# A change to a kernel

A Trainium2 kernel in raw Bass. Each change is traced through the code before it is run; then its result is given, and at the end why.

## The inputs

From the reference program:

~~~python
D_MODEL = 1024
BATCH = 1
SEQ = 256
DEPTH = 2
SGU_CHUNK = 128
SGU_GROUPS = 4
SGU_WIDTH = 512
SGU_GROUP_W = SGU_WIDTH // SGU_GROUPS
SSM_WIDTH = 512
SSM_GROUP = 16
SSM_GROUPS = SSM_WIDTH // SSM_GROUP
SSM_STATE = 64
DT_MIN = 0.001
DT_MAX = 0.1
ATT_HEADS = 8
HEAD_DIM = 64
ATT_WIDTH = ATT_HEADS * HEAD_DIM
MOBA_BLOCK = 256
MOBA_TOPK = 3
Q_CHUNK = 128
N_BRANCH = 3
IN_COLS = 2 * SGU_WIDTH + SSM_WIDTH + 3 * ATT_WIDTH + N_BRANCH * D_MODEL
D_FF = -(-8 * D_MODEL // (3 * 256)) * 256
DN_ALPHA = (2 * DEPTH) ** 0.25
DN_BETA = (8 * DEPTH) ** -0.25
LN_EPS = 1e-5
NEG_INF = -1e30
DEPTH_2 = 1
CTX_LEN = 256
GRID_W = 64
H_M = 8
D_HM = 64
W_M = H_M * D_HM
H_R = 8
D_HR = 64
W_R = H_R * D_HR
MIX_W = W_M + W_R
W_LORA = 64
A_LORA = 64
G_LORA = 128
CONV_K = 3
CONV_CH = 2 * W_M + 3 * W_R
SECTION_WIDTHS = (W_M, W_M, W_R, W_R, W_R, W_M, W_M, 4 * H_M, W_LORA, W_LORA, A_LORA, G_LORA)
IN_COLS_2 = sum(SECTION_WIDTHS)
CHUNK = 64
N_GROUPS = 4
E_PER_GROUP = 8
def setup_inputs(seed=0):
    out = dict(first_inputs(seed))
    for name, value in second_inputs(seed + 1).items():
        if name != "x":
            out[name + "_2"] = value
    return out
def setup_inputs(seed=0):
    import zlib
    import numpy as np
    out = dict(_drawn_inputs(seed))
    spreads = {}
    factors = {'sgu_ln_g': 5.478,
     'sgu_ln_b': 7.02,
     'sgu_b': 4.491,
     'ssm_lambda_re': 64.0,
     'ssm_lambda_im': 28.896,
     'ssm_log_dt': 27.24,
     'ssm_b_re': 37.44,
     'ssm_b_im': 35.856,
     'ssm_c_re': 23.56,
     'ssm_c_im': 30.296,
     'glu_b': 25.149,
     'm_bias_i_2': 3.523,
     'm_norm_w_2': 3.095,
     'r_kk_2': 35.754,
     'r_ka_2': 3.331,
     'r_norm_w_2': 3.056,
     'r_norm_b_2': 14.485,
     'ln2_b_2': 2.823,
     'rt_g_b_2': 4.578,
     'rt_e_b_2': 12.711}
    for name, (base, spread) in spreads.items():
        noise = np.random.default_rng([zlib.crc32(name.encode()), seed]).standard_normal(out[name].shape)
        drawn = base * np.exp(spread * noise) if base else spread * noise
        out[name] = jnp.asarray(drawn.astype(out[name].dtype))
    for name, factor in factors.items():
        out[name] = (out[name] * factor).astype(out[name].dtype)
    return out
~~~

## The kernel

This version passes the check below. Parts that the changes do not touch are left out, as marked.

~~~python
import math
from contextlib import ExitStack
import numpy as np
import concourse.bass as bass
from concourse import mybir
ALU = mybir.AluOpType
ACT = mybir.ActivationFunctionType
AX_X = mybir.AxisListType.X
F32 = mybir.dt.float32
P = 128
D = 1024
DC = D // P
T = 256
TT = T // P
DEPTH = 2
BANK = 512
BANKS = 8
# ... lines 18 to 20 left out
HEADS = 8
HD = 64
# ... lines 23 to 27 left out
TWO_PI = 6.283185
MAGIC = 1.5 * 2.0 ** 23
# ... lines 30 to 44 left out
    return units + [None] * (-len(units) % SLOTS)
def layer_groups():
# ... lines 47 to 67 stand in the diff
        keys += [("br", x, i) for i in range(4)]
    keys += [("mo", tt, hf) for tt in range(TT) for hf in range(2)]
# ... lines 70 to 74 left out
def layer_closes():
    closes = {("ssm", 1): ("w_in", 2), ("v", 1): ("w_in", 1), ("u", 1): ("w_in", 0), ("q", 1): ("w_in", 3),
              ("k", 1): ("w_in", 4), ("av", 1): ("w_in", 5), ("glu", 1): ("glu_w", 0), ("br", 0, 3): ("w_a", 0),
              ("br", 1, 3): ("w_b", 0), ("br", 2, 3): ("w_c", 0)}
    closes |= {("gate", 2 * c + 1): ("w_in", 6 + c) for c in range(6)}
# ... lines 80 to 85 stand in the diff
        self.name, self.times, self.groups, self.units, self.closes = name, times, groups, units, closes
class Tickets:
    def __init__(self, phases, pick, n, counted=lambda ph, key: 1):
        self.at, base = {}, [0] * n
        for ph in phases:
            per = [0] * n
            keys = pick(ph)
            assert n == BANKS or ph.times == 1 or len(keys) % n == 0
            here = {}
            for i, key in enumerate(keys):
# ... lines 96 to 102 left out
    def value(self, key, it, ago=0):
# ... lines 104 to 106 left out
class Chain:
    def __init__(self, sem, base=0, it=0, per=0):
        self.sem, self.base, self.it, self.per, self.n = sem, base, it, per, 0
    def count(self):
        self.n += 1
        return self.it * self.per + (self.base + self.n)
    def end(self, times=1):
        assert times == 1 or self.per == self.n, f"a run of the body has {self.n} steps"
        return self.base + times * self.n
class Kit:
    def __init__(self, nc, ctx, phases, events):
# ... lines 118 to 128 left out
        sem = lambda name: ctx.enter_context(nc.semaphore(name))
        self.bank_filled = [sem(f"bank{b}_filled") for b in range(BANKS)]
        self.bank_drained = [sem(f"bank{b}_drained") for b in range(BANKS)]
# ... lines 132 to 135 left out
        self.sem = {name: sem(name) for name in events}
        self.psum = ctx.enter_context(nc.psum_tensor("psum", [P, BANKS, BANK], F32))
        self.slot = ctx.enter_context(nc.sbuf_tensor("ring", [P, SLOTS, SLOT], F32))
    def bank(self, key):
        return self.psum[:, self.banks.at[key][0], :]
    def full(self, key):
        return self.used_up(self.closes[key]) if key in self.closes else self.bank_filled[self.banks.at[key][0]]
    def full_count(self, key, it=0, ago=0):
        if key in self.closes:
            return self.ring.value(self.closes[key], it, ago)[1] + 1
        return self.fills.value(key, it, ago)[1]
    def empty(self, key):
        return self.bank_drained[self.banks.at[key][0]]
    def empty_count(self, key, it=0):
        return self.banks.value(key, it)[1]
    def drained_count(self, key, it=0, ago=0):
        return self.banks.value(key, it, ago)[1] + 1
    def used_up(self, key):
        return self.slot_used[self.ring.at[key][0]]
    def free_count(self, key, it=0):
# ... lines 156 to 158 left out
    def landed_count(self, key, it=0):
        _, first, per = self.landings.at[key]
# ... lines 161 to 165 left out
    def count(self, name, it=0, n=None):
        unit = 16 if name.startswith("dma_") else 1
        n = self.per[name] if n is None else n
        return it * (self.per[name] * unit) + n * unit
LAYER_EVENTS = dict(
    params_free=1, dma_params=29, dma_ln=4, x_in=4, dt_row=1, ssm_dt=1, ssm_angle=1, ssm_trig=1, ssm_bbar=1,
    angle=8, cos_sin=8, scanned=8, h_ready=8, y_gelu=4, glu_out=1,
# ... lines 173 to 175 left out
def layer_sync(sp, K, A):
    with sp.Fori(0, DEPTH) as l:
# ... lines 178 to 182 left out
        def load_in(c):
            sp.wait_ge(K.used_up(("w_in", c)), K.free_count(("w_in", c), l))
            sp.sem_inc(K.sync_steps, 1)
# ... lines 186 to 190 left out
        sp.sem_inc(K.sync_steps, 1)
# ... lines 192 to 210 left out
        for kind, c in list(filter(None, layer_units()))[2:]:
            if kind == "w_in":
                load_in(c)
            elif kind in src:
                sp.wait_ge(K.used_up((kind, c)), K.free_count((kind, c), l))
                sp.sem_inc(K.sync_steps, 1)
                weights = rows(src[kind])
                sp.dma_start(K.slot_like((kind, c), weights), weights).then_inc(K.landed((kind, c)), 16)
            elif kind == "w_out":
                if c == 0:
                    sp.wait_ge(K.empty(("y", 3)), K.drained_count(("y", 3), l))
                    sp.sem_inc(K.sync_steps, 1)
# ... lines 223 to 225 left out
                sp.sem_inc(K.sync_steps, 1)
                weights = rows(A["w_out"])[:, :, c * BANK:(c + 1) * BANK]
                sp.dma_start(K.slot_like((kind, c), weights), weights).then_inc(K.landed((kind, c)), 16)
            elif kind == "w13":
                sp.wait_ge(K.used_up((kind, c)), K.free_count((kind, c), l))
                sp.sem_inc(K.sync_steps, 1)
# ... lines 232 to 234 left out
            else:
                sp.wait_ge(K.used_up((kind, c)), K.free_count((kind, c), l))
                sp.sem_inc(K.sync_steps, 1)
                weights = rows(A["ffn_w2"])[:, c * W2_ROWS:min((c + 1) * W2_ROWS, FC), :]
                sp.dma_start(K.slot_like((kind, c), weights), weights).then_inc(K.landed((kind, c)), 16)
def layer_tensor(pe, K):
# ... lines 241 to 244 left out
    with pe.Fori(0, DEPTH) as l:
# ... lines 246 to 266 left out
        def tokens(name, unit, tiles=range(TT)):
            pe.wait_ge(K.landed(("w_in", unit)), K.landed_count(("w_in", unit), l))
            w = K.weights(("w_in", unit), DC, BANK)
            for tt in tiles:
                pe.wait_ge(K.empty((name, tt)), K.empty_count((name, tt), l))
                bank = K.bank((name, tt))
# ... lines 273 to 282 stand in the diff
            turned("xT", tt)
            tokens("v", 1, [tt])
        project("ssm", 2)
        pe.wait_ge(K.sem["dma_params"], K.count("dma_params", l))
        pe.wait_ge(K.empty(("vec", 0)), K.empty_count(("vec", 0), l))
        bank = K.bank(("vec", 0))
# ... lines 289 to 292 left out
        bank = K.bank(("wT", 0))
# ... lines 294 to 296 left out
        for i, nat in enumerate((K.c_nat_re, K.c_nat_im)):
# ... lines 298 to 302 left out
        project("u", 0)
        pe.wait_ge(K.sem["ssm_bbar"], K.count("ssm_bbar", l))
        for i, nat in enumerate((K.bbar_re, K.bbar_im)):
            pe.wait_ge(K.empty(("BT", i)), K.empty_count(("BT", i), l))
            bank = K.bank(("BT", i))
# ... lines 308 to 314 stand in the diff
                for i in range(2):
                    pe.wait_ge(K.empty(("BT", i)), K.drained_count(("BT", i), l))
                    pe.wait_ge(K.empty(("ssm", i)), K.drained_count(("ssm", i), l))
            for j in range(2):
                pe.wait_ge(K.empty(("bu", n, j)), K.empty_count(("bu", n, j), l))
            for i, w in enumerate((K.bT_re, K.bT_im)):
                for j in range(2):
                    rows = slice(32 * (j0 + j), 32 * (j0 + j) + 32)
                    ins = pe.matmul(pairs(K.bank(("bu", n, j)))[:, i, :], w[rows, b * P:(b + 1) * P], K.zssm[rows, b, :],
                                    start=True, stop=True)
                    if i == 1:
                        ins.then_inc(K.full(("bu", n, j)), 1)
        def state_outputs(b):
# ... lines 328 to 332 left out
            for half in range(2):
                pe.wait_ge(K.sem["h_ready"], K.count("h_ready", l, 2 * b + half + 1))
                for j in range(2):
# ... lines 336 to 345 stand in the diff
        for i in range(2):
            pe.wait_ge(K.empty(("mix", i)), K.empty_count(("mix", i), l))
            bank = pairs(K.bank(("mix", i)))
            bias = K.sgu_bias[0:1, 2 * i * P:(2 * i + 2) * P].rearrange("o (j t) -> o j t", j=2)
            pe.matmul(bank.rearrange("p j (a t) -> p j a t", a=TT), K.ones[0:1, 0:P],
                      bias.unsqueeze(2).broadcast_to([1, 2, TT, P]), start=True, stop=False)
# ... lines 352 to 357 left out
        def attend_scores(h):
# ... lines 359 to 362 left out
            pe.sem_inc(K.tensor_steps, 1)
# ... lines 364 to 369 left out
            for i, (bank, rows) in enumerate(two):
# ... lines 371 to 379 left out
        def attend_out(hp):
            pe.wait_ge(K.empty(("o", hp)), K.empty_count(("o", hp), l))
            bank = K.bank(("o", hp))
            for h in (2 * hp, 2 * hp + 1):
                pe.wait_ge(K.empty(("pT", h)), K.drained_count(("pT", h), l))
                if h == 0:
                    for i in range(TT):
                        pe.wait_ge(K.empty(("av", i)), K.drained_count(("av", i), l))
                    pe.sem_inc(K.tensor_steps, 1)
                out = bank[(h % 2) * HD:(h % 2) * HD + HD, 0:T]
                pe.matmul(out, K.av[:, 0, h * HD:(h + 1) * HD], K.probT[:, h % 2, 0:T], start=True, stop=False)
                ins = pe.matmul(out[:, P:T], K.av[:, 1, h * HD:(h + 1) * HD], K.probT[:, h % 2, T:T + P], start=False, stop=True)
            ins.then_inc(K.full(("o", hp)), 1)
# ... lines 393 to 395 left out
            channels(("gate",), n, w, K.xT, j0=2 * (n % 2))
# ... lines 397 to 412 stand in the diff
            for i in range(4):
# ... lines 414 to 417 left out
        attend_values(HEADS - 1)
# ... lines 419 to 423 left out
        attend_out(HEADS // 2 - 1)
        pe.wait_ge(K.empty(("o", HEADS // 2 - 1)), K.drained_count(("o", HEADS // 2 - 1), l))
# ... lines 426 to 429 left out
        pe.sem_inc(K.sem["params_free"], 1)
# ... lines 431 to 440 left out
        def up(c, tokens=slice(0, T), first=True, last=True):
            both = K.weights(("w13", c), 2 * DC, FFN_COLS)
            for i, name in enumerate(("f1", "f3")):
# ... lines 444 to 462 left out
        for key in banks:
# ... lines 464 to 487 left out
def layer_scalar(act, K):
    with act.Fori(0, DEPTH) as l:
        def drain(key, dst, fn=ACT.Copy, src=lambda bank: bank, **kw):
# ... lines 491 to 500 left out
        for i in range(2):
            drain(("ssm", i), K.zssm[:, 2 * i:2 * i + 2, :], src=pairs)
# ... lines 503 to 507 left out
        drain(("CT", 1), K.cT_im, src=blocks, scale=-1.0)
        act.wait_ge(K.sem["ssm_angle"], K.count("ssm_angle", l))
# ... lines 510 to 535 stand in the diff
            drain(("av", tt), K.av[:, tt, :])
        def turned(n):
# ... lines 538 to 540 left out
        for n in range(HEADS):
# ... lines 542 to 544 left out
            act.activation(K.prob[:, n % 2, 0:P], K.score[:, n % 2, 0:P], ACT.Exp, bias=K.negmax[:, n % 2, 0:1],
                           scale=HD ** -0.5, accum_out=K.rowsum[:, n % 2, 0:1])
# ... lines 547 to 560 stand in the diff
        K.link_act.end(DEPTH)
        turned(HEADS - 1)
        act.wait_ge(K.sem["y_gelu"], K.count("y_gelu", l))
        for i in range(2):
            act.wait_ge(K.full(("glu", i)), K.full_count(("glu", i), l))
            bank = pairs(K.bank(("glu", i)))
            for j in range(2):
                c = 2 * i + j
                ins = act.activation(K.zssm[:, c, :], bank[:, j, :], ACT.Sigmoid, bias=K.vec[:, 96 + WC + c:97 + WC + c])
            ins.then_inc(K.empty(("glu", i)), 1)
        attended(HEADS // 2 - 1)
# ... lines 572 to 582 left out
def layer_gpsimd(pool, K):
    with pool.Fori(0, DEPTH) as l:
        link = Chain(K.pool_done, 0, l, POOL_LINKS)
        pool.wait_ge(K.sem["dma_params"], K.count("dma_params", l))
        pool.sem_inc(link.sem, 1)
        link.count()
# ... lines 589 to 626 stand in the diff
            pool.wait_ge(link.sem, link.count())
# ... lines 628 to 635 stand in the diff
    with dve.Fori(0, DEPTH) as l:
        link = Chain(K.dve_done, 0, l, 0)
        link.per = K.dve_links
        V, sv = K.vec, K.sv
        tt_op, ts_op = dve.tensor_tensor, dve.tensor_scalar
# ... lines 641 to 644 left out
        dve.tensor_copy(V, K.bank(("vec", 0))[:, 0:P]).then_inc(K.empty(("vec", 0)), 1)
        dve.wait_ge(K.empty(("vec", 0)), K.drained_count(("vec", 0), l))
        re, im = V[:, 0:ST], V[:, 32:32 + ST]
# ... lines 648 to 654 left out
        ts_op(sv[:, 7, :], sv[:, 2, :], MAGIC, -MAGIC, ALU.add, ALU.add).then_inc(link.sem, 1)
        dve.wait_ge(link.sem, link.count())
        tt_op(sv[:, 3, :], sv[:, 2, :], sv[:, 7, :], ALU.subtract).then_inc(link.sem, 1)
# ... lines 658 to 660 left out
        ts_op(sv[:, 7, :], sv[:, 4, :], MAGIC, -MAGIC, ALU.add, ALU.add).then_inc(link.sem, 1)
        dve.wait_ge(link.sem, link.count())
        tt_op(sv[:, 4, :], sv[:, 4, :], sv[:, 7, :], ALU.subtract).then_inc(K.sem["ssm_angle"], 1)
# ... lines 664 to 690 left out
        tt_op(sv[:, 9, :], sv[:, 9, :], sv[:, 10, :], ALU.subtract).then_inc(link.sem, 1)
# ... lines 692 to 695 left out
        tmp = K.dve_tmp[:, 0, :].rearrange("p (t h) -> p t h", h=32)
# ... lines 697 to 700 left out
        tt_op(K.bbar_re, K.bbar_re, tmp, ALU.subtract).then_inc(link.sem, 1)
# ... lines 702 to 707 left out
        def stats(src, mv, st, n):
# ... lines 709 to 711 left out
            dve.sem_inc(link.sem, 1)
# ... lines 713 to 716 left out
            dve.wait_ge(K.empty(("v", tt)), K.drained_count(("v", tt), l))
            stats(K.v_ln[:, tt, :], K.v_mv[:, tt, :], K.bn, 1)
# ... lines 719 to 725 stand in the diff
            b_re, b_im = both[:, :, 0:T], both[:, :, T:2 * T]
            c, s = (split(a, 2) for a in (c, s))
            t = t.rearrange("p a (j t) -> p a j t", j=2)
            tt_op(t[:, 0, :], b_re, c, ALU.mult).then_inc(link.sem, 1)
            dve.wait_ge(link.sem, link.count())
            tt_op(t[:, 1, :], b_im, s, ALU.mult).then_inc(link.sem, 1)
            dve.wait_ge(link.sem, link.count())
            tt_op(t[:, 3, :], b_re, s, ALU.mult).then_inc(K.empty(("bu", n, 0)), 1)
            tt_op(t[:, 2, :], b_im, c, ALU.mult).then_inc(K.empty(("bu", n, 1)), 1)
            tt_op(t[:, 0, :], t[:, 0, :], t[:, 1, :], ALU.add).then_inc(link.sem, 1)
            dve.wait_ge(link.sem, link.count())
            for i in range(2):
                dve.wait_ge(K.empty(("bu", n, i)), K.drained_count(("bu", n, i), l))
            tt_op(t[:, 2, :], t[:, 2, :], t[:, 3, :], ALU.subtract).then_inc(link.sem, 1)
            dve.wait_ge(link.sem, link.count())
            if n >= 2:
                dve.wait_ge(K.sem["h_ready"], K.count("h_ready", l, n - 1))
            for j in range(2):
                r = K.decay[:, 2 * n + j:2 * n + j + 1].broadcast_to([P, T])
                cols = slice(j * T, (j + 1) * T)
# ... lines 746 to 758 stand in the diff
            bank = K.bank(("mix", i)).rearrange("p (k n) -> p k n", k=2)
            tt_op(K.uT[:, 2 * i:2 * i + 2, :], K.uT[:, 2 * i:2 * i + 2, :], bank, ALU.mult).then_inc(K.empty(("mix", i)), 1)
        for n in range(HEADS):
# ... lines 762 to 766 left out
            slope = 2.0 ** (-8.0 * (n + 1) / HEADS)
# ... lines 768 to 771 left out
            dve.wait_ge(link.sem, link.count())
# ... lines 773 to 790 stand in the diff
            dve.wait_ge(K.full(("br", x, i)), K.full_count(("br", x, i), l))
            m = K.merged[:, 2 * i:2 * i + 2, :]
            out = m if x == 0 else pairs(K.dve_tmp[:, i % 2, :])
# ... lines 794 to 809 left out
        tt_op(K.y_g, K.y_g, K.zssm, ALU.mult).then_inc(K.sem["glu_out"], 1)
# ... lines 811 to 813 left out
        def norm(name, key, row, done):
            for tt in range(TT):
# ... lines 816 to 825 left out
                dve.scalar_tensor_tensor(out=x, in0=x, scalar=K.x_mv[:, tt, 0:1], in1=K.ln_rows[:, row, :],
                                         op0=ALU.subtract, op1=ALU.mult).then_inc(link.sem, 1)
# ... lines 828 to 867 left out
    keys = [("bvec", 0)]
# ... lines 869 to 893 left out
    keys = [("vt", i) for i in range(CHUNKS // 2)]
# ... lines 895 to 924 left out
    keys = [(k, hp) for k in ("ym", "yv") for hp in range(HP)]
# ... lines 926 to 939 left out
    keys = [("xg1", 0), ("first", 0), ("first", 1), ("in1", 0), ("putT1", 0), ("hidT1", 0), ("down1", 0)]
# ... lines 941 to 944 left out
    keys = [("in", 0), ("xg", 0), ("xg", 1), ("hidT", 0), ("in", 1), ("down", 0), ("hidT", 1), ("putT", 0), ("down", 1)]
# ... lines 946 to 1009 left out
def mid_tensor(pe, K):
# ... lines 1011 to 1017 left out
    def strips(c, key, unit):
        pe.wait_ge(K.landed(unit), K.landed_count(unit))
        w = K.weights(unit, DC, BANK)
        pe.wait_ge(K.empty(key), K.empty_count(key))
        bank = K.bank(key)
# ... lines 1023 to 1035 left out
    bank = K.bank(("bvec", 0))
# ... lines 1037 to 1068 left out
    bank = K.bank(("lw", 0))
    product(bank, [(w[:, kc, 32:160], K.hsT[:, kc, :]) for kc in range(DC)], ("lw", 0))
    pe.wait_ge(K.empty(("la", 0)), K.empty_count(("la", 0)))
    bank = K.bank(("la", 0))
    product(bank[0:64, :], [(w[:, kc, 160:224], K.hsT[:, kc, :]) for kc in range(DC)], ("la", 0))
    pe.wait_ge(K.empty(("lg", 0)), K.empty_count(("lg", 0)))
    bank = K.bank(("lg", 0))
    product(bank[:, 0:T], [(w[:, kc, 224:352], K.hsT[:, kc, T:]) for kc in range(DC)], ("lg", 0))
    def all_tokens(name, unit):
        pe.wait_ge(K.landed(("w2in", unit)), K.landed_count(("w2in", unit)))
# ... lines 1079 to 1083 left out
    def latents(name, unit):
        pe.wait_ge(K.landed(("w2in", unit)), K.landed_count(("w2in", unit)))
# ... lines 1086 to 1098 left out
        bank = K.bank(("al", c))
# ... lines 1100 to 1109 left out
        bank = K.bank(("gl", i))
# ... lines 1111 to 1128 left out
        bank = K.bank(("mv", i))
# ... lines 1130 to 1134 left out
        bank = K.bank(("bs", i))
# ... lines 1136 to 1141 left out
        row, key = ("late_row", i), ("late_col", i)
# ... lines 1143 to 1147 left out
    bank = K.bank(("gT", 0))
# ... lines 1149 to 1176 left out
        bank = K.bank(("em", hp))
# ... lines 1178 to 1211 left out
        bank = K.bank((mean, hp))
# ... lines 1213 to 1216 left out
        bank = K.bank((var, hp))
# ... lines 1218 to 1223 left out
def mid_scalar(act, K):
    link = Chain(K.act_done, K.act_base)
    def drain(key, dst, fn=ACT.Copy, n=BANK, parts=slice(None), src=lambda b: b, **kw):
# ... lines 1227 to 1229 left out
    bank = K.bank(("bvec", 0))
# ... lines 1231 to 1249 left out
    for s in range(2):
        for q in (0, 2):
            act.wait_ge(K.full(("hT", s, q)), K.full_count(("hT", s, q)))
            bank = K.bank(("hT", s, q))
            for j in range(2):
                kc = 2 * q + j
                ins = act.activation(K.hsT[:, kc, s * T:(s + 1) * T], bank[:, j * T:(j + 1) * T], ACT.Identity,
                                     scale=K.mod[:, 0, DC + kc, 1 - s:2 - s], bias=K.mod[:, 0, kc, 1 - s:2 - s])
            ins.then_inc(K.empty(("hT", s, q)), 1)
    act.wait_ge(K.sem["gate_x"], K.count("gate_x"))
    for z in range(ZS):
        r = slice(Z0 * z, Z0 * z + HH)
        act.activation(K.row_t[r, :], K.lf_row[r, :], ACT.Abs).then_inc(link.sem, 1)
        act.wait_ge(link.sem, link.count())
        act.activation(K.row_t[r, :], K.row_t[r, :], ACT.Exp, scale=-1.0).then_inc(link.sem, 1)
# ... lines 1265 to 1270 left out
    def centre(name, i, base, dst, n):
        act.wait_ge(K.full((name, i)), K.full_count((name, i)))
        bank = K.bank((name, i))
        if n == 1:
            act.activation(dst[:, i, :], bank, ACT.Copy, scale=K.taps[:, 4, base + i:base + i + 1]).then_inc(K.sem[name + "_center"], 1)
            return
        for j in range(2):
            c = 2 * i + j
            act.activation(dst[:, c, :], bank[:, j * T:(j + 1) * T], ACT.Copy,
                                    scale=K.taps[:, 4, base + c:base + c + 1]).then_inc(K.sem[name + "_center"], 1)
# ... lines 1281 to 1321 left out
    for hp in range(HP):
        for z in range(ZS):
            for hh in range(2):
# ... lines 1325 to 1329 left out
                for s in range(SB):
                    ins = act.activation(K.st[:, hh, z, s, :], bank[:, z * T:(z + 1) * T], ACT.Exp,
                                         bias=K.g_col[:, s, Z0 * z + h:Z0 * z + h + 1])
# ... lines 1333 to 1362 left out
    link = Chain(K.pool_done, K.pool_base)
# ... lines 1364 to 1399 left out
    K.pool_base = link.base + link.n
# ... lines 1401 to 1407 left out
    link = Chain(K.dve_done, K.dve_base)
    tt_op, ts_op, stt = dve.tensor_tensor, dve.tensor_scalar, dve.scalar_tensor_tensor
# ... lines 1410 to 1451 left out
    bank = K.bank(("lif", 0))
# ... lines 1453 to 1488 left out
        bank = K.bank(key)
# ... lines 1490 to 1577 left out
        bank = K.bank(("bs", i)).rearrange("p (k n) -> p k n", k=2)
# ... lines 1579 to 1622 left out
    K.dve_base = link.base + link.n
# ... lines 1624 to 1646 left out
def by_pair(bank, n=P):
    return bank[:, 0:HP * n].rearrange("p (u n) -> p u n", u=HP)
def by_two(bank, n=2):
# ... lines 1650 to 1658 left out
        bank = by_pair(K.bank(key), n * CH)
# ... lines 1660 to 1665 left out
        for key in keys:
# ... lines 1667 to 1672 left out
        key = ("m", c, z)
        pe.wait_ge(K.empty(key), K.empty_count(key))
        bank = by_two(K.bank(key))
# ... lines 1676 to 1681 left out
        t, key = K.wkv[z], ("t1", c, z)
        pe.wait_ge(K.empty(key), K.empty_count(key))
        bank = by_two(K.bank(key))
# ... lines 1685 to 1690 left out
        key = ("vt", i)
        pe.wait_ge(K.empty(key), K.empty_count(key))
        bank = by_two(K.bank(key))
# ... lines 1694 to 1806 left out
        act.activation(t.p_inv, cum, ACT.Exp, scale=DECAY_SCALE).then_inc(K.sem["decay"], 1)
# ... lines 1808 to 1848 left out
    tt_op, stt = dve.tensor_tensor, dve.scalar_tensor_tensor
# ... lines 1850 to 1854 left out
        before, upto = (p[:, :, 0:CH], p[:, :, 1:CH + 1]) if z == 0 else (p[:, :, 1:CH + 1], p[:, :, 0:CH])
# ... lines 1856 to 1863 left out
        key = ("mr", c, z)
# ... lines 1865 to 1878 left out
        key = ("nr", c, z)
# ... lines 1880 to 1883 left out
        t, key = K.wkv[z], ("gr", c, z)
# ... lines 1885 to 1910 left out
        t, key, last = K.wkv[z], grown_by(n, c, z), grown_by(n - 1, c, z)
# ... lines 1912 to 1943 left out
    link = Chain(K.pool_done, K.pool_base)
# ... lines 1945 to 1964 left out
    pool.iota(K.rank, pattern=[[-1, EXPERTS]], base=EXPERTS, channel_multiplier=0, allow_small_or_imprecise_dtypes=True).then_inc(link.sem, 1)
# ... lines 1966 to 1977 left out
    K.pool_base = link.base + link.n
# ... lines 1979 to 1988 left out
    for unit in tail_units():
# ... lines 1990 to 2002 left out
    for unit, sources in (("in", (A["ex_gate_2"], A["ex_up_2"])), ("down", (A["ex_down_2"],))):
# ... lines 2004 to 2019 left out
        bank = K.bank(("out2", tt, hf))
# ... lines 2021 to 2035 left out
        bank = K.bank(("rt", tt))
# ... lines 2037 to 2060 left out
    for key in (("pos", 0), ("pos", 1), ("total", 0)):
# ... lines 2062 to 2079 left out
def tail_scalar(act, K):
# ... lines 2081 to 2093 left out
    for tt in range(TT):
# ... lines 2095 to 2098 left out
        for i in range(2):
# ... lines 2100 to 2102 left out
            for c in range(4):
                kc = 4 * i + c
                ins = act.activation(K.h2T[:, kc, tt * P:(tt + 1) * P], bank[:, c, :], ACT.Identity,
                                     scale=K.mod[:, 1, DC + kc, 0:1], bias=K.mod[:, 1, kc, 0:1])
# ... lines 2107 to 2113 left out
    for tt in range(TT):
        for hf in range(2):
            act.wait_ge(K.full(("h2", tt, hf)), K.full_count(("h2", tt, hf)))
            half = K.x_hat[:, tt, :].rearrange("t (k p) -> t p k", k=DC)[:, hf * (P // 2):(hf + 1) * (P // 2), :]
# ... lines 2118 to 2138 left out
def tail_vector(dve, K):
    link = Chain(K.dve_done, K.dve_base)
    tt_op, ts_op, stt = dve.tensor_tensor, dve.tensor_scalar, dve.scalar_tensor_tensor
# ... lines 2142 to 2144 left out
    dve.sem_inc(K.sem["y_ready"], 4)
# ... lines 2146 to 2165 left out
    for tt in range(TT):
# ... lines 2167 to 2183 left out
        ts_op(K.x_hat[:, tt, :], K.x_tok[:, tt, :], K.x_mv2[:, tt, 0:1], K.x_std2[:, tt:tt + 1], ALU.subtract, ALU.mult).then_inc(K.sem["x4"], 1)
# ... lines 2185 to 2187 left out
    K.dve_base = link.base + link.n
def route(dve, K, link, tt):
    tt_op, ts_op, stt = dve.tensor_tensor, dve.tensor_scalar, dve.scalar_tensor_tensor
    dve.wait_ge(K.full(("rt", tt)), K.full_count(("rt", tt)))
    bank = K.bank(("rt", tt))
# ... lines 2193 to 2207 left out
    ts_op(t[:, 0:G], lg, s[:, 2:3], None, ALU.subtract).then_inc(link.sem, 1)
# ... lines 2209 to 2230 left out
    tt_op(s[:, 1:2], s[:, 2:3], s[:, 4:5], ALU.subtract).then_inc(K.sem["rt_exp"], 1)
    dve.wait_ge(K.sem["route"], K.count("route", 0, tt + 1))
def route_weights(dve, K, link, tt):
    tt_op, ts_op = dve.tensor_tensor, dve.tensor_scalar
# ... lines 2235 to 2244 left out
def plan(dve, K, link):
    tt_op, ts_op, stt = dve.tensor_tensor, dve.tensor_scalar, dve.scalar_tensor_tensor
# ... lines 2247 to 2260 left out
    tt_op(blocks, blocks, its, ALU.subtract).then_inc(link.sem, 1)
# ... lines 2262 to 2264 left out
    tt_op(first, ends, blocks, ALU.subtract).then_inc(link.sem, 1)
# ... lines 2266 to 2268 left out
    stt(out=first, in0=first, scalar=1.0, in1=its, op0=ALU.add, op1=ALU.subtract).then_inc(link.sem, 1)
# ... lines 2270 to 2286 left out
    tt_op, ts_op = dve.tensor_tensor, dve.tensor_scalar
# ... lines 2288 to 2298 left out
def pair_sync(sp, K, A):
    sp.wait_ge(K.sem["planned"], K.count("planned"))
    blocks = block_count(sp, K)
    with sp.Fori(0, PAIRS) as i, sp.If(i * 2 < blocks):
        for j in range(2):
            e = sp.value_load(K.block_expert[0:1, bass.ds(i * 2 + j, 1)], min_val=0, max_val=EXPERTS - 1)
            for unit, sources in (("pair_in", (A["ex_gate_2"], A["ex_up_2"])), ("pair_down", (A["ex_down_2"],))):
                sp.wait_ge(K.used_up((unit, j)), K.free_count((unit, j), i))
                sp.sem_inc(K.sync_steps, 1)
                for a, dst in zip(sources, K.pair_w[unit, j]):
                    k = a.shape[2] // P
                    weights = a[0, bass.ds(e, 1)].rearrange("a (p k) n -> p (a k) n", k=k)
                    sp.dma_start(dst.rearrange("p (k n) -> p k n", k=k), weights).then_inc(K.landed((unit, j)), 16)
# ... lines 2312 to 2314 left out
def pair_tensor(pe, K):
# ... lines 2316 to 2327 left out
    bank = K.bank(("xg1", 0))
# ... lines 2329 to 2337 left out
    bank = K.bank(("in1", 0))
# ... lines 2339 to 2361 left out
    bank = K.bank(("down1", 0))
# ... lines 2363 to 2375 left out
    with pe.Fori(0, PAIRS) as i, pe.If(i * 2 < blocks):
# ... lines 2377 to 2386 left out
        def hidden_turned(j):
# ... lines 2388 to 2390 left out
            pe.sem_inc(K.tensor_steps, 1)
# ... lines 2392 to 2493 left out
def pair_vector(dve, K):
    link = Chain(K.place_done)
# ... lines 2496 to 2500 left out
    K.dve_base = more.base + more.n
# ... lines 2502 to 2504 left out
    dve.tensor_scalar(K.place, K.place, float(PLACES), None, ALU.subtract).then_inc(link.sem, 1)
# ... lines 2506 to 2513 left out
    dve.sem_inc(K.empty(("in1", 0)), 1)
# ... lines 2515 to 2520 left out
    dve.sem_inc(K.empty(("down1", 0)), 1)
# ... lines 2522 to 2532 left out
    with dve.Fori(0, PAIRS) as i, dve.If(i * 2 < blocks):
        link = Chain(K.place_done, FIRST_LINKS, i, PLACE_LINKS)
        weigh(dve, K, link, 2 * PLACES, "weighted")
        def hidden(j):
# ... lines 2537 to 2540 left out
            dve.sem_inc(K.empty(("in", j)), 1)
        def out(j):
# ... lines 2543 to 2547 left out
            dve.sem_inc(K.empty(("down", j)), 1)
# ... lines 2549 to 2553 left out
        dve.tensor_scalar(K.place, K.place, 2.0 * PLACES, None, ALU.subtract).then_inc(link.sem, 1)
# ... lines 2555 to 2563 left out
        dve.sem_inc(link.sem, 1)
        link.count()
def finish_vector(dve, K):
    link = Chain(K.dve_done, K.dve_base)
# ... lines 2568 to 2595 left out
def layer_tiles(K, tile):
    K.x_tok, K.xT = tile(TT, D), tile(DC, T)
    K.uT, K.v_ln, K.zssm, K.y_g, K.oT, K.av = (tile(WC, T) for _ in range(6))
    K.v_ln = K.v_ln.rearrange("p a b -> p (a b)").rearrange("p (a b) -> p a b", a=TT)
    K.av = K.av.rearrange("p a b -> p (a b)").rearrange("p (a b) -> p a b", a=TT)
    at = tile.at
    K.qT, K.kT = tile(WC, T), tile(WC, T)
    tile.at = at
    K.merged = tile(DC, T)
    at = tile.at
    K.hT = tile(FC, T)
    tile.at = at
    K.gates = tile(3 * DC, T)
    K.bT_re, K.bT_im = tile(BANK), tile(BANK)
    K.cT_re, K.cT_im = tile(WC, P), tile(WC, P)
    K.b_nat_re, K.b_nat_im = tile(ST, 32), tile(ST, 32)
    K.c_nat_re, K.c_nat_im = tile(WC, P), tile(WC, P)
    K.w_nat, K.wT = tile(WC, P), tile(WC, P)
    K.vrows, K.vec, K.dtrow, K.sgu_bias = tile(P), tile(P), tile(2), tile(W5)
    K.v_gain, K.v_bias = (K.oT.rearrange("p a b -> p (a b)")[:, i * W5:(i + 1) * W5] for i in range(2))
    K.sv, K.decay = tile(11, ST), tile(ST)
    K.v_mv, K.v_std, K.x_mv, K.x_std, K.bn = tile(TT, 2), tile(TT), tile(TT, 2), tile(TT), tile(2, 6)
    K.score, K.prob, K.probT = tile(2, 3 * P), tile(2, 3 * P), tile(2, 3 * P)
    K.negmax, K.rowsum = tile(2, 2), tile(2, 2)
    K.dve_tmp = tile(4, BANK)
    K.silu = K.dve_tmp[:, 2:4, :]
# ... lines 2622 to 2632 stand in the diff
        self.nk = tile(HP * 3, CH).rearrange("p (u n) t -> p u n t", u=HP)
        self.kr = tile(HP * 5, CH).rearrange("p (u n) t -> p u n t", u=HP)
        self.wu, self.gr = (tile(HP * 2, CH).rearrange("p (u n) t -> p u n t", u=HP) for _ in range(2))
# ... lines 2636 to 2669 left out
    K.head_ones, K.head_mean, K.masks, K.one, K.vec2 = tile(P), tile(P), tile(2 * ZS, CH), tile(CH), tile(P)
    K.masks = K.masks.rearrange("p (z n) t -> p z n t", z=ZS)
# ... lines 2672 to 2738 left out
def constants(pool, K):
# ... lines 2740 to 2744 left out
    for credit in K.bank_drained + K.slot_used:
        pool.sem_inc(credit, 1)
# ... lines 2747 to 2750 left out
    pool.sem_inc(K.sem["params_free"], 1)
# ... lines 2752 to 2766 left out
DVE_LINKS, ACT_LINKS, POOL_LINKS = 118, 8, 67
def program(nc, A, out):
# ... lines 2769 to 2774 left out
    with ExitStack() as ctx:
        sem = lambda name: ctx.enter_context(nc.semaphore(name))
        K = Kit(nc, ctx, phases, LAYER_EVENTS | MID_EVENTS | CHUNK_EVENTS | TAIL_EVENTS | ONE_EVENTS | PAIR_EVENTS)
        K.setup_done, K.dve_done, K.act_done, K.pool_done = map(sem, ("setup_done", "dve_done", "act_done", "pool_done"))
# ... lines 2779 to 2792 left out
        def _(sp):
# ... lines 2794 to 2804 left out
        def _(pool):
# ... lines 2806 to 2810 left out
        def _(act):
# ... lines 2812 to 2818 left out
        def _(pe):
# ... lines 2820 to 2826 left out
        def _(dve):
            for landed in (K.dma_x, K.dma_x_2):
                dve.wait_ge(landed, 16)
                dve.sem_inc(K.sem["x_in"], 2)
# ... lines 2831 to 2851 left out
~~~

## The check

Each version is built for the chip and then run in the instruction-level simulator with its race detector on. The run must end, and the outputs must be finite and agree with the reference within bounds. A version can fail by a data race, a semaphore race, a deadlock, NaN or inf, wrong values, a read of memory that it has not written, or a refusal by the build. The simulator fills memory that was never written with NaN and refuses most reads of bytes that still belong to an earlier tile.

## Change 1, to the kernel above

~~~diff
--- before.py
+++ after.py
@@ -47,21 +47,23 @@
     keys = [("xT", 0), ("xT", 1), ("v", 0), ("xT", 2), ("xT", 3), ("v", 1)] + [("ssm", i) for i in range(2)]
     keys += [("vec", 0), ("wT", 0), ("CT", 0), ("CT", 1)] + [("u", i) for i in range(2)]
     keys += [("BT", 0), ("BT", 1)]
-    keys += [("q", i) for i in range(2)]
-    keys += [None] * (len(keys) % BANKS == BANKS - 1) + [("bu", 0, c) for c in range(2)]
-    keys += [("k", i) for i in range(2)] + [("av", i) for i in range(2)]
+    def states(n):
+        return [None] * (len(keys) % BANKS == BANKS - 1) + [("bu", n, c) for c in range(2)]
+    for n, key in enumerate((("q", 0), ("q", 1), ("k", 0))):
+        keys += [key]
+        keys += states(n)
+    keys += [("k", 1)] + [("av", i) for i in range(2)]
     keys += [("mix", i) for i in range(2)]
     for n in range(HEADS):
         keys += [("sc", n), ("sc", n + 1)] if n % 2 == 0 else []
-        if n < 7:
-            keys += [None] * (len(keys) % BANKS == BANKS - 1) + [("bu", n + 1, c) for c in range(2)]
+        if n < HEADS - AHEAD:
+            keys += states(n + AHEAD)
         keys += [("gate", g) for g in GATES_WITH[n]]
         if n > 0:
             keys += [("pT", n - 1)]
-        if n % 2 == 1:
+        if n % 2 == 0:
+            keys += [("o", n // 2 - 1)] if n > 0 else []
             keys += [("y", n // 2)]
-        elif n > 0:
-            keys += [("o", n // 2 - 1)]
     keys += [("br", 0, i) for i in range(4)] + [("pT", HEADS - 1)]
     keys += [("glu", i) for i in range(2)] + [("o", HEADS // 2 - 1)]
     for x in (2, 1):
@@ -80,6 +82,7 @@
     closes |= {("mo", TT - 1, hf): ("w_out", hf) for hf in range(2)}
     closes |= {("f3", c): ("w13", c) for c in range(FFN_UNITS)}
     return closes | {("f2", TT - 1, 1): ("w2", W2_UNITS - 1)}
+AHEAD = 3
 GATES_WITH = [[0], [1, 2], [3], [4, 5], [6], [7, 8], [9], [10, 11]]
 class Phase:
     def __init__(self, name, times, groups, units, closes):
@@ -273,10 +276,10 @@
                 for kc in range(DC):
                     ins = pe.matmul(bank, K.xT[:, kc, tt * P:(tt + 1) * P], w[:, kc, :], start=kc == 0, stop=kc == DC - 1)
                 ins.then_inc(K.full((name, tt)), 1)
-        def project(name, unit):
+        def project(name, unit, halves=range(2)):
             pe.wait_ge(K.landed(("w_in", unit)), K.landed_count(("w_in", unit), l))
             w = K.weights(("w_in", unit), DC, BANK)
-            for i in range(2):
+            for i in halves:
                 channels((name,), i, w, K.xT)
         for tt in range(TT):
             turn("x_in", "xT", tt)
@@ -308,7 +311,7 @@
             for b in range(WC):
                 ins = pe.transpose(bank[:, b * P:(b + 1) * P], nat[:, 4 * b:4 * b + 4, :].rearrange("p t h -> p (t h)"), ident)
             ins.then_inc(K.full(("BT", i)), 1)
-        project("q", 3)
+        project("q", 3, [0])
         def state_inputs(n):
             b, j0 = n // 2, 2 * (n % 2)
             if n == 0:
@@ -336,10 +339,14 @@
                     jj = 2 * half + j
                     for i, (w, h) in enumerate(((K.cT_re, K.h_re), (K.cT_im, K.h_im))):
                         ins = pe.matmul(bank[jj * 32:jj * 32 + 32, 0:T], w[:, b, jj * 32:jj * 32 + 32],
-                                        h[:, half, j * T:(j + 1) * T], start=i == 0, stop=i == 1)
+                                        h[:, (2 * b + half) % 3, j * T:(j + 1) * T], start=i == 0, stop=i == 1)
             ins.then_inc(K.full(("y", b)), 1)
         state_inputs(0)
-        project("k", 4)
+        project("q", 3, [1])
+        state_inputs(1)
+        project("k", 4, [0])
+        state_inputs(2)
+        project("k", 4, [1])
         tokens("av", 5)
         pe.wait_ge(K.sem["v_ready"], K.count("v_ready", l))
         pe.wait_ge(K.empty(("wT", 0)), K.drained_count(("wT", 0), l))
@@ -397,16 +404,16 @@
         for n in range(HEADS):
             if n % 2 == 0:
                 attend_scores(n)
-            if n < 7:
-                state_inputs(n + 1)
+            if n < HEADS - AHEAD:
+                state_inputs(n + AHEAD)
             for g in GATES_WITH[n]:
                 gates(g)
             if n > 0:
                 attend_values(n - 1)
-            if n % 2 == 1:
+            if n % 2 == 0:
+                if n > 0:
+                    attend_out(n // 2 - 1)
                 state_outputs(n // 2)
-            elif n > 0:
-                attend_out(n // 2 - 1)
         def branch(x, name):
             pe.wait_ge(K.landed((name, 0)), K.landed_count((name, 0), l))
             w = K.weights((name, 0), WC, D)
@@ -510,26 +517,27 @@
         act.activation(K.decay, K.sv[:, 1, :], ACT.Exp)
         act.activation(K.sv[:, 5, :], K.sv[:, 3, :], ACT.Sin, scale=TWO_PI)
         act.activation(K.sv[:, 6, :], K.sv[:, 4, :], ACT.Sin, scale=TWO_PI).then_inc(K.sem["ssm_trig"], 1)
+        def rotation(n):
+            act.wait_ge(K.sem["angle"], K.count("angle", l, n + 1))
+            if n >= 3:
+                act.wait_ge(K.sem["h_ready"], K.count("h_ready", l, n - 2))
+            angle = K.angle[:, n % 2, :]
+            act.activation(K.sin[:, n % 3, :], angle, ACT.Sin, scale=TWO_PI)
+            act.activation(angle, angle, ACT.Abs).then_inc(K.link_act.sem, 1)
+            act.wait_ge(K.link_act.sem, K.link_act.count())
+            act.activation(K.cos[:, n % 3, :], angle, ACT.Sin, scale=-TWO_PI, bias=K.half_pi).then_inc(K.sem["cos_sin"], 1)
+        K.link_act = Chain(K.act_done, 0, l, ACT_LINKS)
         for i in range(2):
+            rotation(i)
             drain(("u", i), K.uT[:, 2 * i:2 * i + 2, :], ACT.Gelu_apprx_tanh, src=pairs)
         for i, dst in enumerate((K.bT_re, K.bT_im)):
             act.wait_ge(K.full(("BT", i)), K.full_count(("BT", i), l))
             act.activation(dst, K.bank(("BT", i)), ACT.Copy).then_inc(K.empty(("BT", i)), 1)
         act.wait_ge(K.sem["v_var"], K.count("v_var", l))
         act.activation(K.v_std, K.v_mv[:, :, 1], ACT.Sqrt).then_inc(K.sem["v_std"], 1)
+        rotation(2)
         for i in range(2):
             drain(("q", i), K.qT[:, 2 * i:2 * i + 2, :], src=pairs)
-        def rotation(n):
-            act.wait_ge(K.sem["angle"], K.count("angle", l, n + 1))
-            if n >= 2:
-                act.wait_ge(K.sem["h_ready"], K.count("h_ready", l, n - 1))
-            act.activation(K.sin[:, n % 2, :], K.angle, ACT.Sin, scale=TWO_PI)
-            act.activation(K.angle, K.angle, ACT.Abs).then_inc(K.link_act.sem, 1)
-            act.wait_ge(K.link_act.sem, K.link_act.count())
-            act.activation(K.cos[:, n % 2, :], K.angle, ACT.Sin, scale=-TWO_PI, bias=K.half_pi).then_inc(K.sem["cos_sin"], 1)
-        K.link_act = Chain(K.act_done, 0, l, ACT_LINKS)
-        rotation(0)
-        rotation(1)
         for i in range(2):
             drain(("k", i), K.kT[:, 2 * i:2 * i + 2, :], src=pairs)
         for tt in range(TT):
@@ -547,14 +555,14 @@
             act.activation(K.prob[:, n % 2, P:3 * P], K.score[:, n % 2, P:3 * P], ACT.Exp,
                                     bias=K.negmax[:, n % 2, 1:2], scale=HD ** -0.5,
                                     accum_out=K.rowsum[:, n % 2, 1:2]).then_inc(K.sem["exped"], 1)
+            if n < HEADS - AHEAD:
+                rotation(n + AHEAD)
             for g in GATES_WITH[n]:
                 drain(("gate", g), K.gates[:, 2 * g:2 * g + 2, :], ACT.Sigmoid, src=pairs)
             if n > 0:
                 turned(n - 1)
             if n > 0 and n % 2 == 0:
                 attended(n // 2 - 1)
-            if n < 6:
-                rotation(n + 2)
             if n % 2 == 1:
                 act.wait_ge(K.empty(("y", n // 2)), K.drained_count(("y", n // 2), l))
                 act.activation(K.y_g[:, n // 2, :], K.zssm[:, n // 2, :], ACT.Gelu_apprx_tanh).then_inc(K.sem["y_gelu"], 1)
@@ -589,38 +597,39 @@
         pool.affine_select(out=K.w_nat, in_=K.w_nat, compare_op=ALU.is_ge, fill=0.0, base=0,
                                     pattern=[[0, WC], [-1, P]], channel_multiplier=1).then_inc(K.sem["tril"], 1)
         def angles(n):
-            if n:
-                pool.wait_ge(K.sem["cos_sin"], K.count("cos_sin", l, n))
-            out = K.angle.rearrange("p (j t) -> p j t", j=2)
+            if n >= 2:
+                pool.wait_ge(K.sem["cos_sin"], K.count("cos_sin", l, n - 1))
+            angle = K.angle[:, n % 2, :]
+            out = angle.rearrange("p (j t) -> p j t", j=2)
             pool.tensor_tensor(out, K.token.unsqueeze(1).broadcast_to([P, 2, T]),
                                     K.sv[:, 3, 2 * n:2 * n + 2].unsqueeze(2).broadcast_to([P, 2, T]), ALU.mult).then_inc(link.sem, 1)
             pool.wait_ge(link.sem, link.count())
             pool.sem_inc(link.sem, 1)
             link.count()
-            pool.tensor_scalar(K.pool_tmp[:, 0, :], K.angle, MAGIC, -MAGIC, ALU.add, ALU.add).then_inc(link.sem, 1)
+            pool.tensor_scalar(K.pool_tmp[:, 0, :], angle, MAGIC, -MAGIC, ALU.add, ALU.add).then_inc(link.sem, 1)
             pool.wait_ge(link.sem, link.count())
-            pool.tensor_tensor(K.angle, K.angle, K.pool_tmp[:, 0, :], ALU.subtract).then_inc(K.sem["angle"], 1)
+            pool.tensor_tensor(angle, angle, K.pool_tmp[:, 0, :], ALU.subtract).then_inc(K.sem["angle"], 1)
             pool.wait_ge(K.sem["angle"], K.count("angle", l, n + 1))
         def turn_back(n):
             pool.wait_ge(K.sem["scanned"], K.count("scanned", l, n + 1))
-            if n >= 2:
-                pool.wait_ge(K.full(("y", (n - 2) // 2)), K.full_count(("y", (n - 2) // 2), l))
-            c, s, t = K.cos[:, n % 2, :], K.sin[:, n % 2, :], K.pool_tmp
+            if n >= 3:
+                pool.wait_ge(K.full(("y", (n - 3) // 2)), K.full_count(("y", (n - 3) // 2), l))
+            c, s, t = K.cos[:, n % 3, :], K.sin[:, n % 3, :], K.pool_tmp
             pool.tensor_tensor(t[:, 0, :], K.g_re[:, n % 2, :], c, ALU.mult).then_inc(link.sem, 1)
             pool.wait_ge(link.sem, link.count())
             pool.tensor_tensor(t[:, 1, :], K.g_im[:, n % 2, :], s, ALU.mult).then_inc(link.sem, 1)
             pool.wait_ge(link.sem, link.count())
-            pool.tensor_tensor(K.h_re[:, n % 2, :], t[:, 0, :], t[:, 1, :], ALU.subtract).then_inc(link.sem, 1)
+            pool.tensor_tensor(K.h_re[:, n % 3, :], t[:, 0, :], t[:, 1, :], ALU.subtract).then_inc(link.sem, 1)
             pool.wait_ge(link.sem, link.count())
             pool.tensor_tensor(t[:, 0, :], K.g_re[:, n % 2, :], s, ALU.mult).then_inc(link.sem, 1)
             pool.wait_ge(link.sem, link.count())
             pool.tensor_tensor(t[:, 1, :], K.g_im[:, n % 2, :], c, ALU.mult).then_inc(link.sem, 1)
             pool.wait_ge(link.sem, link.count())
-            pool.tensor_tensor(K.h_im[:, n % 2, :], t[:, 0, :], t[:, 1, :], ALU.add).then_inc(K.sem["h_ready"], 1)
+            pool.tensor_tensor(K.h_im[:, n % 3, :], t[:, 0, :], t[:, 1, :], ALU.add).then_inc(K.sem["h_ready"], 1)
             pool.wait_ge(K.sem["h_ready"], K.count("h_ready", l, n + 1))
         pool.wait_ge(K.sem["ssm_angle"], K.count("ssm_angle", l))
-        angles(0)
-        angles(1)
+        for n in range(AHEAD):
+            angles(n)
         pool.wait_ge(K.sem["v_norm"], K.count("v_norm", l))
         for tt in range(TT):
             pool.tensor_tensor(K.v_ln[:, tt, :], K.v_ln[:, tt, :], K.v_gain, ALU.mult).then_inc(link.sem, 1)
@@ -628,8 +637,8 @@
             ins = pool.tensor_tensor(K.v_ln[:, tt, :], K.v_ln[:, tt, :], K.v_bias, ALU.add)
         ins.then_inc(K.sem["v_ready"], 1)
         for n in range(8):
-            if n < 6:
-                angles(n + 2)
+            if n < HEADS - AHEAD:
+                angles(n + AHEAD)
             turn_back(n)
         link.end(DEPTH)
 def layer_vector(dve, K):
@@ -719,7 +728,9 @@
         ts_op(K.v_mv[:, :, 1], K.v_mv[:, :, 1], LN_EPS, None, ALU.add).then_inc(K.sem["v_var"], 1)
         def scan(n):
             dve.wait_ge(K.sem["cos_sin"], K.count("cos_sin", l, n + 1))
-            c, s, t = K.cos[:, n % 2, :], K.sin[:, n % 2, :], K.dve_tmp
+            if n:
+                dve.wait_ge(K.sem["scanned"], K.count("scanned", l, n))
+            c, s, t = K.cos[:, n % 3, :], K.sin[:, n % 3, :], K.dve_tmp
             dve.wait_ge(K.full(("bu", n, 0)), K.full_count(("bu", n, 0), l))
             dve.wait_ge(K.full(("bu", n, 1)), K.full_count(("bu", n, 1), l))
             both = K.psum[:, K.banks.at["bu", n, 0][0]:K.banks.at["bu", n, 0][0] + 2, :]
@@ -746,13 +757,14 @@
                 dve.tensor_tensor_scan(K.g_re[:, n % 2, cols], r, t[:, 0, j, :], 0.0, ALU.mult, ALU.add)
                 ins = dve.tensor_tensor_scan(K.g_im[:, n % 2, cols], r, t[:, 2, j, :], 0.0, ALU.mult, ALU.add)
             ins.then_inc(K.sem["scanned"], 1)
-        scan(0)
         dve.wait_ge(K.sem["v_std"], K.count("v_std", l))
         dve.reciprocal(K.v_std, K.v_std).then_inc(link.sem, 1)
         dve.wait_ge(link.sem, link.count())
         for tt in range(TT):
             ins = ts_op(K.v_ln[:, tt, :], K.v_ln[:, tt, :], K.v_mv[:, tt, 0:1], K.v_std[:, tt:tt + 1], ALU.subtract, ALU.mult)
         ins.then_inc(K.sem["v_norm"], 1)
+        for n in range(AHEAD):
+            scan(n)
         for i in range(2):
             dve.wait_ge(K.empty(("u", i)), K.drained_count(("u", i), l))
             dve.wait_ge(K.full(("mix", i)), K.full_count(("mix", i), l))
@@ -773,18 +785,18 @@
             dve.tensor_reduce(K.negmax[:, b, 1:2], K.score[:, b, P:3 * P], AX_X, ALU.max).then_inc(link.sem, 1)
             dve.wait_ge(link.sem, link.count())
             ts_op(K.negmax[:, b, :], K.negmax[:, b, :], -HD ** -0.5, None, ALU.mult).then_inc(K.sem["neg_max"], 1)
-            if n < 7:
-                scan(n + 1)
+            if n < HEADS - AHEAD:
+                scan(n + AHEAD)
+            if n % 2 == 1:
+                c = n // 2
+                dve.wait_ge(K.full(("y", c)), K.full_count(("y", c), l))
+                dve.scalar_tensor_tensor(out=K.zssm[:, c, :], in0=K.zssm[:, c, :], scalar=V[:, 96 + c:97 + c],
+                                                   in1=K.bank(("y", c))[:, 0:T], op0=ALU.mult, op1=ALU.add).then_inc(K.empty(("y", c)), 1)
             dve.wait_ge(K.sem["exped"], K.count("exped", l, n + 1))
             dve.reciprocal(K.rowsum[:, b, :], K.rowsum[:, b, :]).then_inc(link.sem, 1)
             dve.wait_ge(link.sem, link.count())
             ts_op(K.prob[:, b, 0:P], K.prob[:, b, 0:P], K.rowsum[:, b, 0:1], None, ALU.mult)
             ts_op(K.prob[:, b, P:3 * P], K.prob[:, b, P:3 * P], K.rowsum[:, b, 1:2], None, ALU.mult).then_inc(K.sem["probs"], 1)
-            if n % 2 == 1:
-                c = n // 2
-                dve.wait_ge(K.full(("y", c)), K.full_count(("y", c), l))
-                dve.scalar_tensor_tensor(out=K.zssm[:, c, :], in0=K.zssm[:, c, :], scalar=V[:, 96 + c:97 + c],
-                                                   in1=K.bank(("y", c))[:, 0:T], op0=ALU.mult, op1=ALU.add).then_inc(K.empty(("y", c)), 1)
         pairs = lambda bank: bank.rearrange("p (k n) -> p k n", k=2)
         def gated(x, i):
             dve.wait_ge(K.empty(("gate", 4 * x + i)), K.drained_count(("gate", 4 * x + i), l))
@@ -2622,11 +2634,12 @@
     at = tile.at
     K.ln_rows = tile(4, D)
     tile.at = at
-    K.cos, K.sin, K.g_re, K.g_im = (tile(2, BANK) for _ in range(4))
-    K.h_re, K.h_im = tile(2, BANK), tile(2, BANK)
+    K.cos, K.sin = tile(3, BANK), tile(3, BANK)
+    K.g_re, K.g_im = tile(2, BANK), tile(2, BANK)
+    K.h_re, K.h_im = tile(3, BANK), tile(3, BANK)
     K.bbar_re, K.bbar_im = (h.rearrange("p a b -> p (a b)")[:, 0:ST * 32].rearrange("p (a b) -> p a b", a=ST)
                             for h in (K.h_re, K.h_im))
-    K.angle, K.pool_tmp = tile(BANK), tile(2, BANK)
+    K.angle, K.pool_tmp = tile(2, BANK), tile(2, BANK)
 class Wkv:
     def __init__(self, tile):
         self.x = tile(HP * 16, CH).rearrange("p (u n) t -> p u n t", u=HP)
~~~

### Trace

1. Hunks, in order.
 - `layer_groups`: PSUM key order. `bu` pairs 0 to 2 go between `q0`, `q1`, `k0`, `k1`; later pairs run `AHEAD` heads early; `y` moves to even heads, after `o`.
 - `AHEAD = 3`.
 - `project` takes `halves`; `q` and `k` are split around `state_inputs(0..2)`.
 - `state_outputs` reads `h` slot `(2 * b + half) % 3`.
 - Tensor head loop: `state_inputs(n + 3)`, with `state_outputs` on even heads.
 - Scalar: `rotation` moves earlier and uses two `angle` slots and three `cos`/`sin` slots.
 - GpSimd: `angles` and `turn_back` use the new slots and counts.
 - Vector: `scan` gains a `scanned` wait, scans 0 to 2 follow `v_norm`, and the `y` drain comes before `exped`.
 - Tiles: `cos`, `sin`, `h_re`, `h_im` grow from two slots to three, `angle` from one to two.

2. Bank positions (position mod 8 is the bank). The unchanged head of the list ends with BT0 14, BT1 15. New: q0 16, bu0 17/18, q1 19, bu1 20/21, k0 22, None 23, bu2 24/25, k1 26, av 27/28, mix 29/30, sc0 31, sc1 32, bu3 33/34, gate0 35, y0 36, bu4 37/38, gates 39/40, pT0 41, sc2/sc3 42/43, bu5 44/45, gate3 46, pT1 47, o0 48, y1 49, bu6 50/51, gates 52/53, pT2 54, sc4/sc5 55/56, bu7 57/58. Every `bu` pair is adjacent (banks 1,2; 4,5; 0,1; 1,2; 5,6; 4,5; 2,3; 1,2), as `K.psum[:, b:b + 2, :]` in `scan` needs. The Tensor program issues keys in this order.

3. Do the three-slot buffers recycle safely? `rotation(n)` waits `h_ready` n-2, so `turn_back(n-3)`, the last reader of `cos[n % 3]`, is done; that call itself waited for `scan(n-3)`. `angles(n)` waits `cos_sin` n-1, so `rotation(n-2)` has left angle slot n%2. `turn_back(3)` and `turn_back(4)` wait for y0, 5 and 6 for y1, 7 for y2: each is the reader of h slot n%3. `g` still has two slots, and `scan(n)` waits `h_ready` n-1. `dve_tmp` passes between scans under `K.sem["scanned"]` at n. These close.

4. Do the aliases hold? `ln_rows` takes 4096 floats. Before, that was cos, sin, g_re, g_im; now it is cos 1536, sin 1536, g_re 1024, exactly 4096. Its reload line is left out, but the printed wait on `("y", 3)` drained follows every reader of these buffers. `bbar` takes `ST*32` = 512 floats, h slot 0; `turn_back(0)` follows `scan(0)`, which follows bu0, which follows the BT transposes. Closed.

5. Space: cos, sin, h_re, h_im and angle add 512 floats each, 10 KiB per partition. `SLOTS`, `SLOT` and the constants are left out, so no total can be formed. Nothing printed shows an overflow.

6. Is there a deadlock? `scan(2)` waits `h_ready` 1; the GpSimd engine reaches `turn_back(0)` after `v_norm`, which now precedes scan 0, and after `angles(3)`, which needs `rotation(1)`. `scan(4)` in head 1 needs `turn_back(2)`, behind `angles(5)`, which needs `rotation(3)` from Scalar head 0. y1 in Tensor head 2 needs `turn_back(3)`, hence `scan(3)` from head 0. `scan(7)` in head 4 needs `turn_back(5)`, hence y1 from head 2. y3 in head 6 needs `scan(7)` from head 4. No cycle. Link counts stay equal: eight rotations and the same eight scans and angles.

7. When is a `bu` bank given back? Tensor writes `pairs(K.bank(("bu", n, j)))[:, i, :]`: bank j holds re in half 0 and im in half 1. Vector takes `b_re, b_im = both[:, :, 0:T], both[:, :, T:2 * T]`, so each of the four products reads both banks. The last two are:
`tt_op(t[:, 3, :], b_re, s, ALU.mult).then_inc(K.empty(("bu", n, 0)), 1)`
`tt_op(t[:, 2, :], b_im, c, ALU.mult).then_inc(K.empty(("bu", n, 1)), 1)`.
The first bank is released at the end of the third product, while the fourth still reads the im half of that same bank. Only a user that waits, directly or through another engine, for the second bank's release or for something later on Vector is ordered after the fourth product.

8. Did the old order always supply that? Old positions: bu0 18/19, followed eight later by sc0/sc1 26/27. Their waits are in left-out lines, but the score pair takes both banks. Old bu1 28/29 was followed by pT0 36 and y0 37; pT0 needs `probs` of head 0, which Vector issues after `scan(1)` has waited for both drains. Old bu2 32/33 was followed by bu3 40/41, which waits for both banks. Old bu3 40/41 was followed by gate 5 at 48, but gate 4 at 47 first takes the bank of sc3, drained in Vector head 3, after `scan(3)`. Old bu4 45/46 was followed by bu5 53/54, both waited. So the early release was covered each time by its successors.

9. New successors of bu0, banks 1 and 2: bank 1 (17) goes to 25, the second bank of bu2; bank 2 (18) goes to 26, k1. `state_inputs(2)` waits only
`for j in range(2): pe.wait_ge(K.empty(("bu", n, j)), ...)`:
bank 0 (from q0, drained by Scalar) and bank 1 (released by the third product of `scan(0)`). Bank 2's release, raised by the fourth product, is waited for only by k1, which comes after.

10. Does another edge put the fourth product of `scan(0)` before this write? Before `state_inputs(2)` Tensor waited for CT1 (q1), u0 and u1 (bu1), BT0 (k0) and q0. u, BT and q are drained by Scalar, whose `rotation(0)`, `rotation(1)` and `rotation(2)` depend on `angles`, which depend on `ssm_angle` and `cos_sin`, never on a scan (`rotation` needs `h_ready` only from n = 3). Weights for q and k come through the ring and do not name scan 0. No edge covers it.

11. Does time separate them? Scan 0 now follows `v_norm`, which waits for `v_std` from Scalar; Scalar goes on to `rotation(2)` and the q drain while Vector normalises. Tensor may well be stopped at exactly bank 1's release. It then writes bu2 into bank 1, the im half included, while Vector's fourth product reads that half. The Trainium skill's PSUM page says two engines on one bank and quadrant at once collide, with no arbitration; Vector's own queue order gives Tensor nothing, since its wait is met by the third product.

12. Remaining places: bu1 (20/21, banks 4 and 5) has the same fault. Bank 4 goes to av1 at 28, and `tokens` waits only for `K.empty(("av", 1))`, released by the third product of `scan(1)`; mix0 at 29 waits for the other bank, later. bu3 33 goes to pT0, which needs `probs` of head 0, after `scan(3)`: covered. bu2 24 goes to sc1 at 32; mix1 before it needs nothing from scan 2, but sc0/sc1 waits are unseen.

13. Weighing: slots, counts, aliases and progress hold; space is unknown. The certain fault is the unordered pair of Vector's `b_im` read of bank 1 in `scan(0)` and Tensor's bu2 write to bank 1, repeated with av1 on bank 4. The missing edge exists on every schedule, so a race detector should report it in the first layer. Forecast: a data race in PSUM.

Verdict before the run: it fails with a data race (chance of passing: 6 in 100).

### Result

The version failed with a data race.

~~~text
PsumBankConflict: PSUM bank conflict (core 0): PE WRITE(psum) and the earlier DVE READ(psum) both use PSUM bank 1, partitions 0-31, and nothing orders them: the earlier instruction is DVE instruction #43 and engine PE is only synchronized with DVE instructions through #42.
Prior Instruction I-9017 : DVE TensorTensor out=[dt.float32@arena_set+28771:[[40856, 128], [1, 512]]] in=[dt.float32@psum_set+768:[[4096, 128], [512, 2], [1, 256]], dt.float32@arena_set+29795:[[40856, 128], [1, 512]]] op=AluOpType.mult  update:S[bank2_drained]++1
Current Instruction I-2701 :  PE Matmult out=[dt.float32@psum_set+512:[[4096, 128], [1, 256]]] in=[dt.float32@arena_set+1314689:[[40856, 32], [1, 256]], dt.float32@arena_set+1326849:[[40856, 32], [1, 128]]] start_tensor_calc=True stop_tensor_calc=True tile_size=(32, 128) tile_position=(32, 0) 
~~~

## Trying a fix

Step 9 found it: PE's bu2 matmul writes bank 1 while DVE #43, the fourth product of `scan(0)`, reads it; #42 had released it. Both banks must be released after the fourth product; the repair sits in `scan`, so step 12's bu1/av1 pair closes too.

~~~diff
--- before.py
+++ after.py
@@ -742,10 +742,10 @@
             tt_op(t[:, 1, :], b_im, s, ALU.mult).then_inc(link.sem, 1)
             dve.wait_ge(link.sem, link.count())
-            tt_op(t[:, 3, :], b_re, s, ALU.mult).then_inc(K.empty(("bu", n, 0)), 1)
+            tt_op(t[:, 3, :], b_re, s, ALU.mult)
             tt_op(t[:, 2, :], b_im, c, ALU.mult).then_inc(K.empty(("bu", n, 1)), 1)
             tt_op(t[:, 0, :], t[:, 0, :], t[:, 1, :], ALU.add).then_inc(link.sem, 1)
             dve.wait_ge(link.sem, link.count())
-            for i in range(2):
-                dve.wait_ge(K.empty(("bu", n, i)), K.drained_count(("bu", n, i), l))
+            dve.wait_ge(K.empty(("bu", n, 1)), K.drained_count(("bu", n, 1), l))
+            dve.sem_inc(K.empty(("bu", n, 0)), 1)
             tt_op(t[:, 2, :], t[:, 2, :], t[:, 3, :], ALU.subtract).then_inc(link.sem, 1)
             dve.wait_ge(link.sem, link.count())
~~~

The first bank is now released only after Vector has waited for the fourth product, which its queue completes after the third; every later user of either bank is ordered after all four reads. Each bank still gets one increment per pair, and the link count is unchanged. No tile grows. The release needs nothing from Tensor, so no cycle appears. Unseen lines and a later fault hidden by this one remain the risk. Chance of passing: 84 in 100.

The patched version passed the check.

The pass confirms that releasing the first bank only after Vector's wait for the fourth product closes the race, in a simulator run alone, since the patched version was not run on a chip. It cures the fault and keeps all of the change. It gives up handing back the first bank during the fourth product and the sum after it. Waits for both releases at each Tensor user of the first bank would be another place.

## Why change 1 failed

The rule, one engine at a time on a bank and quadrant, is in the Trainium skill's PSUM page, which measures wrong reads and error 1004, so a chip run with overlap would be harmed. Before the change, Tensor's wait for `v_ready` covered bu0: GpSimd raises it after `v_norm`, which Vector raised after `scan(0)`. Moving `scan(0)` behind `v_norm` and bu2 ahead of that wait lost this cover.

The trace in hindsight. Steps 7, 9 and 10, which hold, decided it. The message adds one detail: the write it names is the re half, so the reported clash is of the bank and not of bytes; the im-half write that follows it in the same bank, which step 11 names, is unordered too. Step 8 rested on left-out waits for sc0/sc1 and `probs` and on the left-out drain of sc3, missed the printed edge through `v_norm` and `v_ready` that covered sc0/sc1, and traced successors only for bu0 to bu4; step 12 left the sc1 wait open and traced no new successors for bu4 to bu7. The second fault, av1 on bank 4 after bu1, was not reported for the failing version; the patched version lacks it, since the first bank is now released after the fourth product. The pass also settles space and progress for those tiles and that order.

To carry over. When a change reorders PSUM bank assignments, check for each bank that its new user on another engine is ordered after the last access to any part of the bank in the same quadrants, by the release itself or by another edge, since an early release may have been safe only through an edge that the old order supplied.
